# A change to a kernel

A Trainium2 kernel in Tile. Each change is traced through the code before it is run; then its result is given, and at the end why.

## The inputs

From the reference program:

~~~python
D_MODEL = 1024
BATCH = 1
SEQ = 1024
DEPTH = 2
N_MIXERS = 2
N_A_LAYERS = (DEPTH + 1) // 2
N_B_LAYERS = DEPTH // 2
NORM_EPS = 1e-5
D_FF = 4 * D_MODEL
N_MOD = 6
S5_WIDTH = D_MODEL
S5_GROUP = 16
S5_GROUPS = S5_WIDTH // S5_GROUP
S5_STATE = 64
S5_CHUNK = 128
S5_DT_MIN = 0.001
S5_DT_MAX = 0.1
M2_D_INNER = 2 * D_MODEL
M2_HEADDIM = 64
M2_HEADS = M2_D_INNER // M2_HEADDIM
M2_GROUPS = 4
M2_HPG = M2_HEADS // M2_GROUPS
M2_STATE = 128
M2_CONV = 4
M2_CHUNK = 128
M2_CONV_DIM = M2_D_INNER + 2 * M2_GROUPS * M2_STATE
M2_IN_DIM = M2_D_INNER + M2_CONV_DIM + M2_HEADS
M2_DT_MIN = 0.001
M2_DT_MAX = 0.1
kernel_name = 'hybrid_s5_ssd_adaln_trunk'
~~~

The reference program's inputs, by name, type and shape:

~~~text
x: float32 [1, 1024, 1024]
c: float32 [1, 1024]
ada_w: float32 [2, 1024, 6144]
ada_b: float32 [2, 6144]
norm_mix_g: float32 [2, 1024]
norm_mlp_g: float32 [2, 1024]
mlp_w1: float32 [2, 1024, 4096]
mlp_w2: float32 [2, 4096, 1024]
s5_w_in: float32 [1, 1024, 1024]
s5_lambda_re: float32 [1, 64, 64]
s5_lambda_im: float32 [1, 64, 64]
s5_log_dt: float32 [1, 64]
s5_b_re: float32 [1, 64, 64, 16]
s5_b_im: float32 [1, 64, 64, 16]
s5_c_re: float32 [1, 64, 16, 64]
s5_c_im: float32 [1, 64, 16, 64]
s5_d: float32 [1, 1024]
s5_w_glu: float32 [1, 1024, 2048]
s5_b_glu: float32 [1, 2048]
m2_w_in: float32 [1, 1024, 5152]
m2_conv_w: float32 [1, 4, 3072]
m2_conv_b: float32 [1, 3072]
m2_dt_bias: float32 [1, 32]
m2_a_log: float32 [1, 32]
m2_d: float32 [1, 32]
m2_norm_g: float32 [1, 2048]
m2_w_out: float32 [1, 2048, 1024]
final_norm_g: float32 [1024]
~~~

## The kernel

This version passes the check below.

~~~python
import math
import struct
from contextlib import ExitStack
from types import SimpleNamespace
import concourse.bass as bass
import concourse.tile as tile
from concourse import mybir
from concourse.masks import make_identity
from concourse._compat import with_exitstack
F32 = mybir.dt.float32
F32R = mybir.dt.float32r
I32 = mybir.dt.int32
AF = mybir.ActivationFunctionType
ALU = mybir.AluOpType
PSUM = bass.MemoryType.PSUM
DRAM = bass.MemoryType.DRAM
P = 128
D = 1024
L = 1024
HT = 512
KT = D // P
EPS = 1e-5
MAGIC = 12582912.0
TWO_PI = 6.283185
C_ADAB = 0
C_GMIX = 96
C_GMLP = 112
C_GFIN = 128
C_BGLU = 136
C_CONVW = 152
C_CONVB = 248
C_D = 272
C_NG = 288
C_N = 304
def bits(v):
    return struct.unpack("I", struct.pack("f", v))[0]
def unbits(v):
    return struct.unpack("f", struct.pack("I", v))[0]
def half_of(half):
    return slice(half * HT, half * HT + HT)
def blk(i, n=P):
    return slice(i * n, i * n + n)
def psum(K):
    K.turn += 1
    if K.wide and K.turn % 7 >= 4:
        return K.pw.tile([P, 512], F32, tag="pw", name="pd")
    return K.ps.tile([P, 512], F32, tag="ps", name="pd")
def psw(K):
    return K.pw.tile([P, 512], F32, tag="pw", name="pm")
def tmp(K, name):
    return K.tmp.tile([P, 512], F32, tag="t", bufs=6, name=name)
def split(K, hi, lo, src):
    K.nc.scalar.copy(hi, src)
    K.nc.vector.tensor_tensor(lo, src, hi.bitcast(F32), op=ALU.subtract)
def unit(K, src):
    raw = K.raw.tile([P, 1024], F32, tag="raw", name="raw")
    K.nc.sync.dma_start(raw, src)
    hi = K.wt.tile([P, 1024], F32R, tag="whi", name="whi")
    lo = K.wt.tile([P, 1024], F32R, tag="wlo", name="wlo")
    split(K, hi, lo, raw)
    return hi, lo
def mm3(K, ps, terms):
    n = len(terms)
    for i, (wh, wl, xh, xl) in enumerate(terms):
        K.nc.tensor.matmul(ps, wh, xh, start=i == 0, stop=False)
        K.nc.tensor.matmul(ps, wh, xl, start=False, stop=False)
        K.nc.tensor.matmul(ps, wl, xh, start=False, stop=i == n - 1)
def project(K, u, h, half):
    p = psum(K)
    wh, wl = u
    mm3(K, p, [(wh[:, blk(k)], wl[:, blk(k)], *h[k][half]) for k in range(KT)])
    return p
def rsqrt(K, y, v):
    V = K.nc.vector
    n = v.shape[1]
    i = K.tmp.tile([P, n], I32, tag="rsi", name="rsi")
    t = K.tmp.tile([P, n], F32, tag="rst", name="rst")
    V.tensor_scalar(i, v.bitcast(I32), 1, None, op0=ALU.logical_shift_right)
    V.tensor_scalar(i, i, -1, 0x5F3759DF, op0=ALU.mult, op1=ALU.add)
    yy = i.bitcast(F32)
    for _ in range(3):
        V.scalar_tensor_tensor(t, yy, -0.5, yy, op0=ALU.mult, op1=ALU.mult)
        V.tensor_tensor(t, t, v, op=ALU.mult)
        V.scalar_tensor_tensor(y, t, 1.5, yy, op0=ALU.add, op1=ALU.mult)
        yy = y
def pss(K):
    return K.pss.tile([P, 512], F32, tag="pss", name="pn")
def spread(K, y, bank=pss):
    pb = bank(K)
    for j in range(4):
        K.nc.tensor.matmul(pb[:, blk(j)], y[:, j:j + 1].to_broadcast([P, P]), K.ident, start=True, stop=True)
    return pb
def rstd_half(K, xs, bank=pss):
    nc = K.nc
    ss = K.tmp.tile([P, 512], F32, tag="ss", bufs=1, name="ss")
    for k, xa in enumerate(xs):
        if k == 0:
            nc.scalar.activation(ss, xa, AF.Square)
        else:
            sq = tmp(K, "sq")
            nc.scalar.activation(sq, xa, AF.Square)
            nc.vector.tensor_tensor(ss, ss, sq, op=ALU.add)
    pt = pss(K)
    for j in range(4):
        nc.tensor.matmul(pt[:, j:j + 1], ss[:, blk(j)], K.ones, start=True, stop=True)
    v = K.tmp.tile([P, 4], F32, tag="rsv", name="rsv")
    nc.vector.tensor_scalar(v, pt[:, 0:4], 1.0 / D, EPS, op0=ALU.mult, op1=ALU.add)
    y = K.tmp.tile([P, 4], F32, tag="rsy", name="rsy")
    rsqrt(K, y, v)
    return spread(K, y, bank)
def rstd_first(K, x, load):
    nc = K.nc
    pr = [psw(K), psw(K)]
    for k in range(KT):
        load(k)
        for f in range(2):
            sq = tmp(K, "sq")
            nc.scalar.activation(sq, x[k][f], AF.Square)
            nc.tensor.matmul(pr[f][0:1], K.ones, sq, start=k == 0, stop=k == KT - 1)
    row = K.wt.tile([P, 1024], F32, tag="whi", name="row")
    for f in range(2):
        nc.scalar.copy(row[0:1, half_of(f)], pr[f][0:1])
    pt = pss(K)
    for j in range(8):
        nc.tensor.matmul(pt[:, j:j + 1], row[0:1, blk(j)], K.ones[0:1], start=True, stop=True)
    v = K.tmp.tile([P, 8], F32, tag="rfv", name="rfv")
    nc.vector.tensor_scalar(v, pt[:, 0:8], 1.0 / D, EPS, op0=ALU.mult, op1=ALU.add)
    y = K.tmp.tile([P, 8], F32, tag="rfy", name="rfy")
    rsqrt(K, y, v)
    return [spread(K, y[:, f * 4:f * 4 + 4], b) for f, b in ((0, psw), (1, pss))]
def norm_half(K, x, h, half, G, sh):
    pb = rstd_half(K, [x[k][half] for k in range(KT)])
    h_half(K, h, half)
    for k in range(KT):
        norm_tile(K, x[k][half], h[k][half], pb, G[:, k:k + 1], sh[:, k:k + 1])
def norm_tile(K, x, h, pb, G, sh):
    nc = K.nc
    t = tmp(K, "nt")
    hi, lo = h
    nc.vector.scalar_tensor_tensor(t, x, G, pb, op0=ALU.mult, op1=ALU.mult)
    nc.scalar.activation(hi, t, AF.Identity, bias=sh)
    nc.vector.scalar_tensor_tensor(lo, t, sh, hi.bitcast(F32), op0=ALU.add, op1=ALU.subtract)
def h_tile(K, k, half, s, dtype=F32R):
    nm = f"h{k}{half}{'hl'[s]}"
    return K.hp.tile([P, HT], dtype, tag=nm, name=nm)
def h_half(K, h, half):
    for k in range(KT):
        h[k][half] = (h_tile(K, k, half, 0), h_tile(K, k, half, 1))
def h_new():
    return [[None, None] for _ in range(KT)]
def x_tiles(pool, order=range(KT)):
    x = h_new()
    for k in order:
        for f in range(2):
            x[k][f] = pool.tile([P, HT], F32, tag=f"x{k}{f}", name=f"x{k}{f}")
    return x
def x_load(K, x, src):
    for k in range(KT):
        for f in range(2):
            K.nc.sync.dma_start(x[k][f], src[k, :, half_of(f)])
def together(main, other, ratio):
    for _ in main:
        for _ in range(ratio):
            next(other, None)
def drain(gen):
    for _ in gen:
        pass
def mod_setup(K, c):
    nc = K.nc
    t = K.raw.tile([P, 1024], F32, tag="raw", name="craw")
    nc.sync.dma_start(t, c.to_broadcast([P, D]))
    K.cond = K.const.tile([P, D], F32, name="cond")
    nc.scalar.activation(K.cond, t, AF.Tanh, scale=0.5)
    nc.vector.scalar_tensor_tensor(K.cond, K.cond, 1.0, t, op0=ALU.add, op1=ALU.mult)
    cc, tc = K.tmp.tile([P, 8], F32, tag="cc", name="cc"), K.tmp.tile([P, 8], F32, tag="ct", name="ct")
    nc.sync.dma_start(cc, K.io.ccol)
    nc.scalar.activation(tc, cc, AF.Tanh, scale=0.5)
    K.condc = K.const.tile([P, 8], F32, name="condc")
    nc.vector.scalar_tensor_tensor(K.condc, tc, 1.0, cc, op0=ALU.add, op1=ALU.mult)
    K.mod = K.const.tile([P, 96], F32, name="mod")
    K.G = K.const.tile([P, 32], F32, name="G")
def mod_block(K, ada, i, j):
    nc = K.nc
    o = i * 48 + j * 8
    acc = K.tmp.tile([P, 8], F32, tag="macc", name="macc")
    for k in range(8):
        mod_dot(K, ada[i, j * 8 + k], acc[:, k:k + 1])
        if k < 7:
            yield
    m = K.mod[:, o:o + 8]
    nc.vector.scalar_tensor_tensor(
        m, acc, 0.5, K.cst[:, C_ADAB + o:C_ADAB + o + 8], op0=ALU.mult, op1=ALU.add
    )
    if j in (1, 4):
        s = i * 2 + (j == 4)
        g0 = (C_GMLP if j == 4 else C_GMIX) + i * 8
        nc.vector.scalar_tensor_tensor(
            K.G[:, s * 8:s * 8 + 8], m, 1.0, K.cst[:, g0:g0 + 8], op0=ALU.add, op1=ALU.mult
        )
    yield
def mod_dot(K, w, acc):
    r = K.raw.tile([P, 1024], F32, tag="raw", name="ada")
    K.nc.sync.dma_start(r, w)
    K.nc.vector.scalar_tensor_tensor(r, r, 1.0, K.cond, op0=ALU.mult, op1=ALU.mult, accum_out=acc)
def mod_first(K, ada, k):
    V = K.nc.vector
    pm = psw(K)
    for j in range(2):
        r = K.raw.tile([P, 1024], F32, tag="raw", name="ada")
        K.nc.sync.dma_start(r, ada[j * 8 + k])
        for i in range(KT):
            K.nc.tensor.matmul(
                pm[:, j:j + 1], r[:, blk(i)], K.condc[:, i:i + 1], start=i == 0, stop=i == KT - 1
            )
    m = K.mod[:, k:16:8]
    V.scalar_tensor_tensor(m, pm[:, 0:2], 0.5, K.cst[:, C_ADAB + k:C_ADAB + 16:8], op0=ALU.mult, op1=ALU.add)
    V.scalar_tensor_tensor(
        K.G[:, k:k + 1], K.mod[:, 8 + k:9 + k], 1.0, K.cst[:, C_GMIX + k:C_GMIX + k + 1], op0=ALU.add, op1=ALU.mult
    )
def mod_gate(K, ada, k):
    V = K.nc.vector
    acc = K.tmp.tile([P, 1], F32, tag="mac1", name="mac1")
    mod_dot(K, ada[0, 16 + k], acc)
    m = K.mod[:, 16 + k:17 + k]
    V.scalar_tensor_tensor(m, acc, 0.5, K.cst[:, C_ADAB + 16 + k:C_ADAB + 17 + k], op0=ALU.mult, op1=ALU.add)
    V.tensor_scalar(K.g1h[:, k:k + 1], m, 0.5, None, op0=ALU.mult)
def mods(K, ada, i, js):
    for j in js:
        yield from mod_block(K, ada, i, j)
def modv(K, i, j):
    return K.mod[:, i * 48 + j * 8:i * 48 + j * 8 + 8]
def mlp(K, apool, x, h, w1, w2, g2, mid):
    nc = K.nc
    for fg in range(8):
        us = [unit(K, w1[fg * 4 + i]) for i in range(4)]
        a = {}
        for f in range(2):
            for i in range(4):
                p = project(K, us[i], h, f)
                r, sq = tmp(K, "r"), tmp(K, "sq")
                hi = apool.tile([P, HT], F32R, tag="ah", name="ah", bufs=8)
                lo = apool.tile([P, HT], F32R, tag="al", name="al", bufs=8)
                nc.scalar.activation(r, p, AF.Relu)
                nc.scalar.activation(hi, r, AF.Square)
                nc.vector.tensor_tensor(sq, r, r, op=ALU.mult)
                nc.vector.tensor_tensor(lo, sq, hi.bitcast(F32), op=ALU.subtract)
                a[f, i] = (hi, lo)
        yield
        us = [unit(K, w2[fg, i]) for i in range(4)]
        for f in range(2):
            for m in range(KT):
                accumulate(K, us, a, f, m, x, g2)
            if fg == 7:
                mid(f)
        yield
def accumulate(K, us, a, f, m, x, gate, to=None):
    p = psum(K)
    wh, wl = us[m // 2]
    o = (m % 2) * 4
    mm3(K, p, [(wh[:, blk(o + k)], wl[:, blk(o + k)], *a[f, k]) for k in range(4)])
    o = (to or x)[m][f]
    K.nc.vector.scalar_tensor_tensor(o, p, gate[:, m:m + 1], x[m][f], op0=ALU.mult, op1=ALU.add)
def exp_acc(K, pool, x, n, minus_one=False):
    V = K.nc.vector
    def T(nm, dt=F32):
        return pool.tile([P, n], dt, tag=f"ea_{nm}{n}", bufs=1, name=f"ea_{nm}")
    xc, k, r, p, ki = T("xc"), T("k"), T("r"), T("p"), T("ki", I32)
    e = T(f"e{int(minus_one)}")
    V.tensor_scalar(xc, x, -87.0, 88.0, op0=ALU.max, op1=ALU.min)
    V.tensor_scalar(k, xc, 1.4426950408889634, MAGIC, op0=ALU.mult, op1=ALU.add)
    V.tensor_scalar(k, k, MAGIC, None, op0=ALU.subtract)
    V.scalar_tensor_tensor(r, k, -0.693359375, xc, op0=ALU.mult, op1=ALU.add)
    V.scalar_tensor_tensor(r, k, 2.12194440e-4, r, op0=ALU.mult, op1=ALU.add)
    fact = [1.0 / math.factorial(i) for i in range(9)]
    V.tensor_scalar(p, r, fact[8], fact[7], op0=ALU.mult, op1=ALU.add)
    for i in range(6, 0, -1):
        V.tensor_tensor(p, p, r, op=ALU.mult)
        V.tensor_scalar(p, p, fact[i], None, op0=ALU.add)
    V.tensor_tensor(p, p, r, op=ALU.mult)
    V.tensor_scalar(k, k, 127.0, None, op0=ALU.add)
    V.tensor_copy(ki, k)
    V.tensor_scalar(ki, ki, 23, None, op0=ALU.logical_shift_left)
    s = ki.bitcast(F32)
    V.tensor_tensor(p, p, s, op=ALU.mult)
    V.tensor_tensor(e, p, s, op=ALU.add)
    if not minus_one:
        return e
    m1 = T("m1")
    V.scalar_tensor_tensor(m1, s, -1.0, p, op0=ALU.add, op1=ALU.add)
    return e, m1
def sines(K, out, t, turn, bias, u):
    V = K.nc.vector
    V.tensor_scalar(u, t, turn, MAGIC, op0=ALU.add, op1=ALU.add)
    V.scalar_tensor_tensor(u, u, MAGIC, t, op0=ALU.subtract, op1=ALU.subtract)
    K.nc.scalar.activation(out, u, AF.Sin, bias=bias, scale=-TWO_PI)
def s5_tables(K, keep, pool, lam):
    nc, V, S = K.nc, K.nc.vector, SimpleNamespace()
    def T(nm, n=64):
        return pool.tile([P, n], F32, name=nm, tag=nm, bufs=1)
    def KT_(nm, n=64):
        return keep.tile([P, n], F32, name=nm, tag=nm, bufs=1)
    Lm = pool.tile([P, 3, 64], F32, name="lam", tag="lam", bufs=1)
    nc.sync.dma_start(Lm, lam.rearrange("a p g -> p a g"))
    re, im, ld = Lm[:, 0], Lm[:, 1], Lm[:, 2]
    o = {}
    for nm, top, bot in (("1", 0.25, 0.0), ("2", 0.5, 0.25)):
        t, b = KT_("o" + nm, 1), KT_("b" + nm, 1)
        V.memset(t[0:64], top)
        V.memset(t[64:128], bot)
        V.tensor_scalar(b, t, TWO_PI, None, op0=ALU.mult)
        o[nm] = (t, b)
    S.sgn, S.nsgn, S.quarter = KT_("sgn", 1), KT_("nsgn", 1), KT_("quarter", 1)
    V.memset(S.sgn[0:64], 1.0)
    V.memset(S.sgn[64:128], -1.0)
    V.tensor_scalar(S.nsgn, S.sgn, -TWO_PI, None, op0=ALU.mult)
    V.memset(S.quarter, TWO_PI / 4)
    dt = exp_acc(K, pool, ld, 64)
    a, th = T("a"), T("th")
    V.tensor_tensor(a, re, dt, op=ALU.mult)
    V.tensor_tensor(th, im, dt, op=ALU.mult)
    m1, em1 = exp_acc(K, pool, a, 64, minus_one=True)
    k, rt = T("thk"), T("rt")
    V.tensor_scalar(k, th, 1 / (2 * math.pi), MAGIC, op0=ALU.mult, op1=ALU.add)
    V.tensor_scalar(k, k, MAGIC, None, op0=ALU.subtract)
    c1 = 6.28125
    c2 = unbits(bits(2 * math.pi - c1) & 0xFFFFF000)
    c3 = 2 * math.pi - c1 - c2
    V.scalar_tensor_tensor(rt, k, -c1, th, op0=ALU.mult, op1=ALU.add)
    V.scalar_tensor_tensor(rt, k, -c2, rt, op0=ALU.mult, op1=ALU.add)
    V.scalar_tensor_tensor(rt, k, -c3, rt, op0=ALU.mult, op1=ALU.add)
    V.tensor_scalar(rt, rt, 1 / (2 * math.pi), None, op0=ALU.mult)
    mag = pool.tile([P, 64, 9], F32, name="mag", tag="mag", bufs=1)
    V.memset(mag[:, :, 0], 1.0)
    V.tensor_copy(mag[:, :, 1], m1)
    for j in range(2, 9):
        V.tensor_tensor(mag[:, :, j], mag[:, :, j - 1], m1, op=ALU.mult)
    S.rho = KT_("rho")
    V.tensor_copy(S.rho, mag[:, :, 8])
    it = pool.tile([P, 132], I32, name="iti", tag="iti", bufs=1)
    nc.gpsimd.iota(it, pattern=[[1, 132]], base=0, channel_multiplier=0)
    S.iota = KT_("iota", 132)
    V.tensor_copy(S.iota, it)
    ph = pool.tile([P, 64, 9], F32, name="ph", tag="ph", bufs=1)
    V.tensor_tensor(
        ph,
        S.iota[:, 0:9].unsqueeze(1).to_broadcast([P, 64, 9]),
        rt.unsqueeze(2).to_broadcast([P, 64, 9]),
        op=ALU.mult,
    )
    S.R = []
    for nm in "12":
        r = keep.tile([P, 64, 9], F32, name="R" + nm, tag="R" + nm, bufs=1)
        u = pool.tile([P, 64, 9], F32, name="su", tag="su", bufs=1)
        sines(K, r, ph, *o[nm], u)
        V.tensor_tensor(r, r, mag, op=ALU.mult)
        S.R.append(r)
    S.phi, kk = KT_("phi"), T("phik")
    V.tensor_scalar(kk, rt, 8.0, MAGIC, op0=ALU.mult, op1=ALU.add)
    V.tensor_scalar(kk, kk, MAGIC, None, op0=ALU.subtract)
    V.scalar_tensor_tensor(S.phi, rt, 8.0, kk, op0=ALU.mult, op1=ALU.subtract)
    s2, nr, ni = T("s2"), T("nr"), T("ni")
    nc.scalar.activation(s2, rt, AF.Sin, scale=TWO_PI / 2)
    nc.scalar.activation(ni, rt, AF.Sin, scale=TWO_PI)
    V.tensor_tensor(s2, s2, s2, op=ALU.mult)
    V.tensor_tensor(s2, s2, m1, op=ALU.mult)
    V.scalar_tensor_tensor(nr, s2, -2.0, em1, op0=ALU.mult, op1=ALU.add)
    V.tensor_tensor(ni, ni, m1, op=ALU.mult)
    den, t = T("den"), T("dent")
    V.tensor_tensor(den, re, re, op=ALU.mult)
    V.tensor_tensor(t, im, im, op=ALU.mult)
    V.tensor_tensor(den, den, t, op=ALU.add)
    V.reciprocal(den, den)
    S.q = []
    for x1, y1, op in ((nr, ni, ALU.add), (ni, nr, ALU.subtract)):
        q, t2 = KT_(f"q{len(S.q)}"), T(f"qt{len(S.q)}")
        V.tensor_tensor(q, x1, re, op=ALU.mult)
        V.tensor_tensor(t2, y1, im, op=ALU.mult)
        V.tensor_tensor(q, q, t2, op=op)
        V.tensor_tensor(q, q, den, op=ALU.mult)
        S.q.append(q)
    S.d = KT_("s5d")
    nc.sync.dma_start(S.d[0:16], K.io.s5_d)
    return S
def s5_gen(K, S, pool, outp, m):
    nc, V, io = K.nc, K.nc.vector, K.io
    def TT(o, a, b, op):
        V.tensor_tensor(o, a, b, op=op)
    def T(shape, tag, bufs=1):
        return pool.tile(shape, F32, name=tag, tag=tag, bufs=bufs)
    def O(shape, tag, bufs=2):
        return outp.tile(shape, F32, name=tag, tag=tag, bufs=bufs)
    BC = T([P, 4, 8, 16], "BC")
    nc.sync.dma_start(BC, io.s5_bc[m])
    Bs, Cs = BC[:, 0:2], BC[:, 2:4]
    gs = blk(m, 8)
    q = [t[:, gs].unsqueeze(2).to_broadcast([P, 8, 16]) for t in S.q]
    bb = T([P, 2, 8, 16], "bb")
    for i, op in ((0, ALU.subtract), (1, ALU.add)):
        bt = T([P, 8, 16], "bt")
        TT(bb[:, i], Bs[:, 0], q[i], ALU.mult)
        TT(bt, Bs[:, 1], q[1 - i], ALU.mult)
        TT(bb[:, i], bb[:, i], bt, op)
    V.tensor_scalar(Cs, Cs, S.sgn, None, op0=ALU.mult)
    def cplx(out, X, Y1, Y2):
        sh = [P, 8, 16, 8]
        t = T(sh, "ct")
        TT(out, X[:, 0].unsqueeze(3).to_broadcast(sh), Y1.unsqueeze(2).to_broadcast(sh), ALU.mult)
        TT(t, X[:, 1].unsqueeze(3).to_broadcast(sh), Y2.unsqueeze(2).to_broadcast(sh), ALU.mult)
        TT(out, out, t, ALU.add)
    R1, R2 = [r[:, gs, :] for r in S.R]
    G = SimpleNamespace()
    ET = T([P, 8, 16, 8], "ET")
    cplx(ET, bb, R1[:, :, 7::-1], R2[:, :, 7::-1])
    G.Fa = O([P, 8, 16, 8], "Fa")
    cplx(G.Fa, Cs, R1[:, :, 1:9], R2[:, :, 1:9])
    G.Fb = O([P, 8, 16, 8], "Fb")
    nc.sync.dma_start(G.Fb[0:64], G.Fa[64:128])
    nc.sync.dma_start(G.Fb[64:128], G.Fa[0:64])
    F0 = T([P, 8, 16], "F0")
    nc.scalar.copy(F0[0:64], Cs[0:64, 0])
    nc.scalar.copy(F0[64:128], Cs[64:128, 1])
    G.E = O([P, 8, 192], "E")
    kp = K.raw.tile([P, 1024], F32, tag="raw", name="kp")[0:16].rearrange("p (t g h) -> p t g h", t=8, g=8)
    p0 = psw(K)
    for g in range(8):
        nc.tensor.matmul(p0[0:16, blk(g, 16)], ET[:, g, :, 7], F0[:, g], start=True, stop=True)
    dI = T([16, 8, 16], "dI")
    TT(
        dI,
        K.ident[0:16, 0:16].unsqueeze(1).to_broadcast([16, 8, 16]),
        S.d[0:16, gs].unsqueeze(2).to_broadcast([16, 8, 16]),
        ALU.mult,
    )
    TT(kp[:, 0], dI, p0[0:16, 0:128].rearrange("p (g h) -> p g h", g=8), ALU.add)
    for qd in range(2):
        qs = blk(qd, 4)
        pe, pk = psum(K), psum(K)
        for g in range(4):
            gg = qd * 4 + g
            nc.tensor.transpose(pe[:, blk(g)], ET[:, gg].rearrange("p h s -> p (h s)"), K.ident)
            nc.tensor.matmul(
                pk[0:16, blk(g)], ET[:, gg, :, 7], G.Fa[:, gg].rearrange("p h t -> p (h t)"), start=True, stop=True
            )
        pe3 = pe.rearrange("p (g s) -> p g s", g=4)
        nc.scalar.copy(G.E[:, qs, 0:128], pe3)
        nc.scalar.copy(G.E[:, qs, 128:192], pe3[:, :, 0:64])
        pk4 = pk[0:16, :].rearrange("p (g h t) -> p t g h", g=4, t=8)
        for t in range(7):
            nc.scalar.copy(kp[:, t + 1, qs, :], pk4[:, t])
    ks = K.kscr[m % 2]
    row = ks[:, :, 0:1024]
    skew = bass.AP(tensor=row.tensor, offset=row.offset, ap=[[8 * 2048, 16], [2048 + 128, 8], [1, 1024]])
    nc.sync.dma_start(skew, kp.rearrange("p t g h -> p (t g h)").unsqueeze(1).to_broadcast([16, 8, 1024]))
    M = K.wt.tile([P, 1024], F32, tag="whi", name="M")
    nc.sync.dma_start(M, row.rearrange("h s x -> (h s) x"))
    G.M = O([P, 8, 16, 8], "Mp")
    nc.scalar.copy(G.M, M.rearrange("p (t g h) -> p g h t", t=8, g=8))
    t, u = T([P, 8, 128], "tph"), T([P, 8, 128], "su")
    for g in range(8):
        nc.scalar.activation(t[:, g, :], S.iota[:, 0:128], AF.Identity, scale=S.phi[:, m * 8 + g:m * 8 + g + 1])
    V.tensor_scalar(u, t, MAGIC, None, op0=ALU.add)
    V.scalar_tensor_tensor(u, u, MAGIC, t, op0=ALU.subtract, op1=ALU.subtract)
    G.co = K.wt.tile([P, 1024], F32, tag="wlo", name="co").rearrange("p (g c) -> p g c", g=8)
    G.si = K.wt.tile([P, 1024], F32, tag="whi", name="si").rearrange("p (g c) -> p g c", g=8)
    nc.scalar.activation(G.si, u, AF.Sin, scale=S.nsgn)
    nc.scalar.activation(t, u, AF.Abs)
    nc.scalar.activation(G.co, t, AF.Sin, scale=-TWO_PI, bias=S.quarter)
    return G
def s5_uproj(K, h, w):
    nc = K.nc
    for m in range(KT):
        u = unit(K, w[m])
        us = K.raw.tile([P, 1024], F32, tag="raw", name="us").rearrange("p (s c) -> p s c", s=8)
        for f in range(2):
            p = project(K, u, h, f)
            nc.scalar.copy(us[:, :, blk(f, 64)], p.rearrange("p (c s) -> p s c", s=8))
        nc.sync.dma_start(K.uscr[m], us)
        yield
def s5_main(K, S, G, m):
    nc, V = K.nc, K.nc.vector
    def TT(o, a, b, op):
        V.tensor_tensor(o, a, b, op=op)
    def quad(t):
        return t.rearrange("p (g c) -> p g c", g=4)
    U = K.wt.tile([P, 1024], F32, tag="wlo", name="U").rearrange("p (g c) -> p g c", g=8)
    nc.sync.dma_start(U, K.uscr[m].rearrange("(g h) s c -> (h s) g c", h=16))
    for qd in range(2):
        g0 = m * 8 + qd * 4
        qs = blk(qd, 4)
        p1, p2 = psw(K), psw(K)
        for g in range(4):
            gg = qd * 4 + g
            nc.tensor.matmul(p1[:, blk(g)], G.E[:, gg, 0:128], U[:, gg, :], start=True, stop=True)
            nc.tensor.matmul(p2[:, blk(g)], G.E[:, gg, 64:192], U[:, gg, :], start=True, stop=True)
        qa, qb = quad(tmp(K, "qa")), quad(tmp(K, "qb"))
        TT(qa, quad(p1), G.co[:, qs], ALU.mult)
        TT(qb, quad(p2), G.si[:, qs], ALU.mult)
        TT(qa, qa, qb, ALU.add)
        for g in range(4):
            V.tensor_tensor_scan(
                qb[:, g, :], S.rho[:, g0 + g:g0 + g + 1].to_broadcast([P, 128]), qa[:, g, :], 0.0,
                op0=ALU.mult, op1=ALU.add,
            )
        r1, r2 = quad(tmp(K, "r1")), quad(tmp(K, "r2"))
        TT(r1, qb, G.co[:, qs], ALU.mult)
        TT(r2, qb, G.si[:, qs], ALU.mult)
        py = psw(K)
        for g in range(4):
            gg = qd * 4 + g
            o = py[:, blk(g)]
            later = py[:, g * P + 1:g * P + P]
            nc.tensor.matmul(o, G.M[:, gg].rearrange("p h t -> p (h t)"), U[:, gg, :], start=True, stop=False)
            for F, r in ((G.Fa, r1), (G.Fb, r2)):
                nc.tensor.matmul(
                    later, F[:, gg].rearrange("p h t -> p (h t)"), r[:, g, 0:127], start=False, stop=F is G.Fb
                )
        gy = tmp(K, "gy")
        nc.scalar.activation(gy, py, AF.Gelu_apprx_tanh)
        nc.sync.dma_start(K.gscr[m, qs].rearrange("g h t c -> (h t) g c"), quad(gy))
        yield
def s5_gather(K, g, m):
    nc, V = K.nc, K.nc.vector
    t = K.raw.tile([P, 1024], F32, tag="raw", name="gfm").rearrange("p (t c) -> p t c", t=8)
    nc.sync.dma_start(t, K.gscr[m].rearrange("g h t c -> (g h) t c"))
    for f in range(2):
        g[m][f] = (h_tile(K, m, f, 0), h_tile(K, m, f, 1))
        hi, lo = [a.rearrange("p (c t) -> p t c", t=8) for a in g[m][f]]
        src = t[:, :, blk(f, 64)]
        nc.scalar.copy(hi, src)
        V.tensor_tensor(lo, src, hi.bitcast(F32), op=ALU.subtract)
def glu(K, x, g, w, ada, mid):
    nc, V = K.nc, K.nc.vector
    bg = K.cst[:, C_BGLU:C_BGLU + 16]
    for mg in range(4):
        us = [unit(K, w[i]) for i in (2 * mg, 8 + 2 * mg, 2 * mg + 1, 9 + 2 * mg)]
        for i in range(2):
            mod_gate(K, ada, 2 * mg + i)
        for f in range(2):
            for i in range(2):
                m = 2 * mg + i
                pv = project(K, us[2 * i], g, f)
                pg = project(K, us[2 * i + 1], g, f)
                t, y = tmp(K, "gt"), tmp(K, "gv")
                nc.scalar.activation(t, pg, AF.Tanh, bias=K.bgh[:, m:m + 1], scale=0.5)
                V.tensor_scalar(t, t, 1.0, K.g1h[:, m:m + 1], op0=ALU.add, op1=ALU.mult)
                V.scalar_tensor_tensor(y, pv, bg[:, m:m + 1], t, op0=ALU.add, op1=ALU.mult)
                V.tensor_tensor(x[m][f], x[m][f], y, op=ALU.add)
            if mg == 3:
                mid(f)
        yield
def ssd_setup(K, keep, pool, h):
    nc, V, S, io = K.nc, K.nc.vector, SimpleNamespace(), K.io
    def TT(o, a, b, op):
        V.tensor_tensor(o, a, b, op=op)
    def T(nm, sh=(P, 256), dt=F32):
        return pool.tile(list(sh), dt, name=nm, tag=nm, bufs=1)
    def KP(nm, sh=(P, 256)):
        return keep.tile(list(sh), F32, name=nm, tag=nm, bufs=1)
    S.tri = KP("tri", (P, P))
    V.memset(S.tri, 1.0)
    nc.gpsimd.affine_select(
        S.tri, S.tri, pattern=[[1, P]], compare_op=ALU.is_ge, fill=0.0, base=0, channel_multiplier=-1
    )
    ones = T("ones", (P, P))
    V.memset(ones, 1.0)
    raw, wh, wl = T("wdt"), T("wdth", dt=F32R), T("wdtl", dt=F32R)
    nc.sync.dma_start(raw, io.w_dt)
    split(K, wh, wl, raw)
    al = T("al", (P, 32))
    nc.sync.dma_start(al, io.a_log.to_broadcast([P, 32]))
    db = T("db", (32, 1))
    nc.sync.dma_start(db, io.dt_bias)
    dtf = T("dtf", (32, 1024))
    for f in range(2):
        p = psum(K)
        mm3(K, p[0:32], [(wh[:, blk(k, 32)], wl[:, blk(k, 32)], *h[k][f]) for k in range(KT)])
        nc.scalar.activation(dtf[:, half_of(f)], p[0:32], AF.Identity, bias=db)
    pt = psum(K)
    for c in range(8):
        nc.tensor.transpose(pt[:, blk(c, 32)], dtf[:, blk(c)], K.ident[0:32, 0:32])
    v, na = T("v"), T("na")
    V.tensor_copy(v, pt[:, 0:256])
    V.tensor_scalar(na, v, -1.0, None, op0=ALU.mult)
    TT(na, na, v, ALU.min)
    e = exp_acc(K, pool, na, 256)
    z, z2, p = T("z"), T("z2"), T("pp")
    V.tensor_scalar(z, e, 2.0, None, op0=ALU.add)
    V.reciprocal(z, z)
    TT(z, z, e, ALU.mult)
    TT(z2, z, z, ALU.mult)
    V.tensor_scalar(p, z2, 2.0 / 17, 2.0 / 15, op0=ALU.mult, op1=ALU.add)
    for n in (13, 11, 9, 7, 5, 3, 1):
        TT(p, p, z2, ALU.mult)
        V.tensor_scalar(p, p, 2.0 / n, None, op0=ALU.add)
    TT(p, p, z, ALU.mult)
    S.dt = KP("dt")
    V.scalar_tensor_tensor(S.dt, v, 0.0, p, op0=ALU.max, op1=ALU.add)
    ea = exp_acc(K, pool, al, 32)
    V.tensor_scalar(ea, ea, -1.0, None, op0=ALU.mult)
    adt = T("adt")
    w = [P, 8, 32]
    TT(
        adt.rearrange("p (c h) -> p c h", c=8), S.dt.rearrange("p (c h) -> p c h", c=8),
        ea.unsqueeze(1).to_broadcast(w), ALU.mult,
    )
    pc, pr = psum(K), psum(K)
    nc.tensor.matmul(pc[:, 0:256], S.tri, adt, start=True, stop=True)
    nc.tensor.matmul(pc[:, 256:512], ones, adt, start=True, stop=True)
    for i in range(2):
        nc.tensor.matmul(pr[:, blk(i)], adt[:, blk(i)], S.tri, start=True, stop=True)
    S.cs, S.ncs, S.cdec, S.ddt = KP("cs"), KP("ncs"), KP("cdec"), KP("ddt")
    V.tensor_copy(S.cs, pc[:, 0:256])
    V.tensor_scalar(S.ncs, S.cs, -1.0, None, op0=ALU.mult)
    nc.scalar.activation(S.cdec, pc[:, 256:512], AF.Exp)
    TT(S.ddt, pc[:, 256:512], S.cs, ALU.subtract)
    nc.scalar.activation(S.ddt, S.ddt, AF.Exp)
    TT(S.ddt, S.ddt, S.dt, ALU.mult)
    rows = T("rows")
    nc.scalar.copy(rows, pr[:, 0:256])
    for i in range(2):
        nc.sync.dma_start(K.csr[blk(i), :], rows[:, blk(i)])
    return S
def ssd_proj(K, pool, h, g):
    nc, V, io = K.nc, K.nc.vector, K.io
    for i in [16 + g, 20 + g] + [g * 4 + j for j in range(4)]:
        u = unit(K, io.w_xbc[i])
        cr = pool.tile([P, 3 + L], F32, tag="cr", name="cr", bufs=2)
        acc = pool.tile([P, L], F32, tag="cacc", name="cacc", bufs=2)
        V.memset(cr[:, 0:3], 0.0)
        for f in range(2):
            p = project(K, u, h, f)
            nc.scalar.copy(cr[:, 3 + f * HT:3 + f * HT + HT], p)
            nc.scalar.activation(
                acc[:, half_of(f)], p, AF.Identity, scale=K.cw[:, i, 3:4], bias=K.cb[:, i:i + 1]
            )
        for t in range(3):
            V.scalar_tensor_tensor(acc, cr[:, t:t + L], K.cw[:, i, t:t + 1], acc, op0=ALU.mult, op1=ALU.add)
        for f in range(2):
            a = acc[:, half_of(f)]
            th = tmp(K, "cth")
            nc.scalar.activation(th, a, AF.Tanh)
            V.scalar_tensor_tensor(a, th, 1.0, a, op0=ALU.add, op1=ALU.mult)
        nc.sync.dma_start(K.xscr[i], acc)
        yield
    for j in range(4):
        u = unit(K, io.w_z[g * 4 + j])
        for f in range(2):
            p = project(K, u, h, f)
            th, zs = tmp(K, "zth"), tmp(K, "zs")
            nc.scalar.activation(th, p, AF.Tanh, scale=0.5)
            V.scalar_tensor_tensor(zs, th, 1.0, p, op0=ALU.add, op1=ALU.mult)
            nc.sync.dma_start(K.zscr[g * 4 + j, :, half_of(f)], zs)
        yield
def ssd_group(K, S, pool, g):
    nc, V = K.nc, K.nc.vector
    dcol = K.cst[:, C_D:C_D + 16]
    def TT(o, a, b, op):
        V.tensor_tensor(o, a, b, op=op)
    def T(nm, sh, bufs=1):
        return pool.tile(sh, F32, name=nm, tag=nm, bufs=bufs)
    prev = None
    for c in range(8):
        tk = blk(c)
        c0 = c * 32 + g * 8
        hc = slice(c0, c0 + 8)
        gj = slice(g * 4, g * 4 + 4)
        xs, zs, bc = T("xs", [P, 4, P], 2), T("zl", [P, 4, P], 2), T("bc", [P, 2, P], 2)
        cb = T("csb", [P, 8, P], 1)
        nc.sync.dma_start(bc, K.xscr[16 + g:24:4, :, tk].rearrange("j p t -> p j t"))
        nc.sync.dma_start(cb, K.csr[hc, :].unsqueeze(0).to_broadcast([P, 8, P]))
        nc.sync.dma_start(xs, K.xscr[gj, :, tk].rearrange("j p t -> p j t"))
        nc.sync.dma_start(zs, K.zscr[gj, :, tk].rearrange("j p t -> p j t"))
        px, pb = psw(K), psw(K)
        for j in range(4):
            nc.tensor.transpose(px[:, blk(j)], xs[:, j, :], K.ident)
        nc.tensor.transpose(pb[:, 0:128], bc[:, 0, :], K.ident)
        nc.tensor.matmul(pb[:, 128:256], bc[:, 0, :], bc[:, 1, :], start=True, stop=True)
        bt, cm = T("bt", [P, P]), T("cm", [P, P])
        nc.scalar.copy(bt, pb[:, 0:128])
        TT(cm, pb[:, 128:256], S.tri, ALU.mult)
        Lm = T("L", [P, 8, P], 2)
        for r in range(8):
            if r < K.nact:
                nc.scalar.activation(Lm[:, r, :], cb[:, r, :], AF.Relu, bias=S.cs[:, c0 + r:c0 + r + 1], scale=-1.0)
            else:
                V.tensor_scalar(Lm[:, r, :], cb[:, r, :], S.ncs[:, c0 + r:c0 + r + 1], 0.0, op0=ALU.add, op1=ALU.min)
        if K.nact:
            nc.scalar.activation(Lm[:, 0:K.nact, :], Lm[:, 0:K.nact, :], AF.Exp, scale=-1.0)
        if K.nact < 8:
            nc.scalar.activation(Lm[:, K.nact:8, :], Lm[:, K.nact:8, :], AF.Exp)
        TT(Lm, Lm, cm.unsqueeze(1).to_broadcast([P, 8, P]), ALU.mult)
        px3 = px.rearrange("p (r q) -> p r q", r=8)
        w = [P, 8, 64]
        xdt, dx = T("xdt", w, 2), T("dx", w)
        TT(xdt, px3, S.dt[:, hc].unsqueeze(2).to_broadcast(w), ALU.mult)
        TT(dx, px3, S.ddt[:, hc].unsqueeze(2).to_broadcast(w), ALU.mult)
        py = psw(K)
        for r in range(8):
            o = (r % 2) * 64
            nc.tensor.matmul(py[o:o + 64, blk(r // 2)], xdt[:, r, :], Lm[:, r, :], start=True, stop=True)
        y = T("y", [P, 4, P], 1)
        for j in range(4):
            V.scalar_tensor_tensor(
                y[:, j, :], xs[:, j, :], dcol[:, g * 4 + j:g * 4 + j + 1], py[:, blk(j)], op0=ALU.mult, op1=ALU.add
            )
        if c > 0:
            ec = T("ec", [P, 4, P])
            nc.scalar.activation(ec[0:64], cb[0:64, 0:8:2, :], AF.Exp)
            nc.scalar.activation(ec[64:128], cb[64:128, 1:8:2, :], AF.Exp)
            po = psw(K)
            for j in range(4):
                nc.tensor.matmul(po[:, blk(j)], prev[:, blk(j)], bc[:, 1, :], start=True, stop=True)
            TT(ec, ec, po.rearrange("p (j t) -> p j t", j=4), ALU.mult)
            TT(y, y, ec, ALU.add)
        yz = T("yz", [P, 4, P], 2)
        TT(yz, y, zs, ALU.mult)
        nc.sync.dma_start(K.yscr[gj, :, tk].rearrange("j p t -> p j t"), yz)
        sq = T("ysq", [P, 512])
        nc.scalar.activation(sq, yz.rearrange("p j t -> p (j t)"), AF.Square)
        pq = psw(K)
        for j in range(4):
            nc.tensor.matmul(pq[:, 0:1], sq[:, blk(j)], K.ones, start=j == 0, stop=j == 3)
        V.tensor_copy(K.ssq[:, g * 8 + c:g * 8 + c + 1], pq[:, 0:1])
        if c < 7:
            pst = psw(K)
            nc.tensor.matmul(pst, bt, dx.rearrange("p r q -> p (r q)"), start=True, stop=True)
            new = T("st", [P, 512], 2)
            if c == 0:
                nc.scalar.copy(new, pst)
            else:
                TT(
                    new.rearrange("p (r q) -> p r q", r=8), prev.rearrange("p (r q) -> p r q", r=8),
                    S.cdec[:, hc].unsqueeze(2).to_broadcast(w), ALU.mult,
                )
                TT(new, new, pst, ALU.add)
            prev = new
        yield
def ssd_out(K, x, g, gate, to=None, mid=None):
    nc, V = K.nc, K.nc.vector
    ng = K.cst[:, C_NG:C_NG + 16]
    us = [unit(K, K.io.w_out[g * 4 + i]) for i in range(4)]
    v = K.tmp.tile([P, 8], F32, tag="ov", name="ov")
    y = K.tmp.tile([P, 8], F32, tag="oy", name="oy")
    V.tensor_scalar(v, K.ssq[:, blk(g, 8)], 1.0 / 512, 4 * EPS, op0=ALU.mult, op1=ALU.add)
    rsqrt(K, y, v)
    a = {}
    for f in range(2):
        pb = spread(K, y[:, f * 4:f * 4 + 4])
        for j in range(4):
            yr = tmp(K, "yr")
            nc.sync.dma_start(yr, K.yscr[g * 4 + j, :, half_of(f)])
            V.scalar_tensor_tensor(yr, yr, ng[:, g * 4 + j:g * 4 + j + 1], pb, op0=ALU.mult, op1=ALU.mult)
            a[f, j] = (h_tile(K, j, f, 0), h_tile(K, j, f, 1))
            split(K, *a[f, j], yr)
        yield
    for f in range(2):
        for m in range(KT):
            accumulate(K, us, a, f, m, x, gate, to)
            if m % 4 == 3:
                yield
        if mid:
            mid(f)
@with_exitstack
def trunk(ctx: ExitStack, tc: tile.TileContext, io, out):
    nc = tc.nc
    K = SimpleNamespace(nc=nc, tc=tc, io=io, turn=0, wide=False, nact=8)
    def perm(name, **kw):
        return ctx.enter_context(tc.tile_pool(name=name, **kw))
    K.const = perm("const", bufs=1)
    K.tmp = perm("tmp", bufs=2)
    K.raw = perm("raw", bufs=4)
    K.wt = perm("wt", bufs=5)
    K.ps = perm("ps", bufs=4, space=PSUM)
    K.pw = perm("pw", bufs=3, space=PSUM)
    K.pss = perm("pss", bufs=1, space=PSUM)
    K.hp = perm("hp", bufs=1)
    dr = perm("dr", bufs=1, space=DRAM)
    def scr(name, shape):
        return dr.tile(shape, F32, name=name)
    K.uscr = scr("uscr", [8, P, 8, 128])
    K.kscr = [scr(f"kscr{i}", [16, 8, 2048]) for i in range(2)]
    K.gscr = scr("gscr", [8, 8, 16, 8, 128])
    K.csr = scr("csr", [256, P])
    K.xscr = scr("xscr", [24, P, L])
    K.zscr = scr("zscr", [16, P, L])
    K.yscr = scr("yscr", [16, P, L])
    K.rscr = scr("rscr", [8, P, L])
    def right(name):
        return tc.alloc_tile_pool(name=name, bufs=1, side="right", reuse_waits="tile")
    def mlp_pools(s):
        ap = right("a" + s)
        for t in ("ah", "al"):
            ap.tile([P, HT], F32R, tag=t, name=t, bufs=8)
        return ap, right("x" + s)
    K.cst = K.const.tile([P, C_N], F32, name="cst")
    nc.sync.dma_start(K.cst, io.cst)
    mod_setup(K, io.c)
    K.ident = K.const.tile([P, P], F32, name="ident")
    make_identity(nc, K.ident)
    K.ones = K.const.tile([P, 1], F32, name="ones")
    nc.vector.memset(K.ones, 1.0)
    K.g1h = K.const.tile([P, 8], F32, name="g1h")
    K.bgh = K.const.tile([P, 8], F32, name="bgh")
    nc.vector.tensor_scalar(K.bgh, K.cst[:, C_BGLU + 8:C_BGLU + 16], 0.5, None, op0=ALU.mult)
    conv = K.const.tile([P, 120], F32, name="conv")
    nc.vector.tensor_scalar(conv, K.cst[:, C_CONVW:C_CONVW + 120], 0.5, None, op0=ALU.mult)
    K.cw = conv[:, 0:96].rearrange("p (i t) -> p i t", t=4)
    K.cb = conv[:, 96:120]
    K.ssq = K.const.tile([P, 32], F32, name="ssq")
    K.wide = True
    keep5 = right("keep5")
    xp = right("x0")
    x0 = [xp.tile([P, 1024], F32, tag=f"x0{k}", name=f"x0{k}") for k in range(KT)]
    x = [[t[:, half_of(f)] for f in range(2)] for t in x0]
    t5 = right("tab5")
    pb = rstd_first(K, x, lambda k: nc.sync.dma_start(x0[k], io.x[k]))
    S = s5_tables(K, keep5, t5, io.lam)
    t5.release()
    h = h_new()
    for f in range(2):
        h_half(K, h, f)
    for k in range(KT):
        mod_first(K, io.ada0, k)
        for f in range(2):
            norm_tile(K, x[k][f], h[k][f], pb[f], K.G[:, k:k + 1], K.mod[:, k:k + 1])
    xp.release()
    main5 = right("main5")
    gen5 = right("gen5")
    z = tmp(K, "kz")
    nc.vector.memset(z, 0.0)
    for ks in K.kscr:
        nc.sync.dma_start(ks.rearrange("h s (r x) -> (h s) r x", r=4), z.unsqueeze(1).to_broadcast([P, 4, 512]))
    K.wide = False
    g = h_new()
    up = s5_uproj(K, h, io.s5_w_in)
    G = {}
    def ahead(m):
        if m < 8:
            next(up)
            G[m] = s5_gen(K, S, gen5, main5, m)
    ahead(0)
    ahead(1)
    for m in range(8):
        drain(s5_main(K, S, G[m], m))
        ahead(m + 2)
        if m >= 6:
            for i in range(4 * (m - 6), 4 * (m - 6) + 4):
                s5_gather(K, g, i)
    gen5.release()
    main5.release()
    keep5.release()
    K.wide = True
    ap, xa = mlp_pools("0")
    x = x_tiles(xa, range(KT - 1, -1, -1))
    x_load(K, x, io.x)
    h = h_new()
    mod0 = mods(K, io.ada, 0, (3, 4, 5))
    for _ in glu(K, x, g, io.s5_w_glu, io.ada, lambda f: norm_half(K, x, h, f, K.G[:, 8:16], modv(K, 0, 3))):
        for _ in range(6):
            next(mod0, None)
    drain(mod0)
    mod1 = mods(K, io.ada, 1, (0, 1, 2, 3, 4, 5))
    h1 = h_new()
    def mid(f):
        norm_half(K, x, h1, f, K.G[:, 16:24], modv(K, 1, 0))
        for k in range(KT):
            nc.sync.dma_start(K.rscr[k, :, half_of(f)], x[k][f])
    for _ in mlp(K, ap, x, h, io.w1[0], io.w2[0], modv(K, 0, 5), mid):
        for _ in range(4):
            next(mod1, None)
    drain(mod1)
    xa.release()
    ap.release()
    K.wide = False
    h = h1
    keep1 = right("keep1")
    cp = right("conv")
    pr = ssd_proj(K, cp, h, 0)
    for _ in range(4):
        next(pr)
    t1 = right("tab1")
    S = ssd_setup(K, keep1, t1, h)
    t1.release()
    sp = right("ssd")
    drain(pr)
    for gr in range(3):
        pr = ssd_proj(K, cp, h, gr + 1)
        together(ssd_group(K, S, sp, gr), pr, 1)
        drain(pr)
    x = [[h_tile(K, 4 + m % 4, f, m // 4, F32) for f in range(2)] for m in range(KT)]
    x_load(K, x, K.rscr)
    g1 = modv(K, 1, 2)
    outs = (s for gr in range(3) for s in ssd_out(K, x, gr, g1))
    together(ssd_group(K, S, sp, 3), outs, 2)
    drain(outs)
    sp.release()
    cp.release()
    keep1.release()
    K.wide = True
    ap, xa = mlp_pools("1")
    x1 = x_tiles(xa)
    h = h_new()
    drain(ssd_out(K, x, 3, g1, x1, lambda f: norm_half(K, x1, h, f, K.G[:, 24:32], modv(K, 1, 3))))
    def final(f):
        pb = rstd_half(K, [x1[k][f] for k in range(KT)])
        for k in range(KT):
            t = tmp(K, "ot")
            gf = K.cst[:, C_GFIN + k:C_GFIN + k + 1]
            nc.vector.scalar_tensor_tensor(t, x1[k][f], gf, pb, op0=ALU.mult, op1=ALU.mult)
            nc.sync.dma_start(out[k, :, half_of(f)], t)
    drain(mlp(K, ap, x1, h, io.w1[1], io.w2[1], modv(K, 1, 5), final))
    xa.release()
    ap.release()
def layout(i):
    import numpy as np
    def units(w):
        m = w.shape[1] // P
        return w.reshape(KT, P, m, P).transpose(2, 1, 0, 3).reshape(m, P, 1024)
    def pairs(w):
        n = w.shape[0] // 512
        return w.reshape(n, 4, P, 4, 2, P).transpose(0, 3, 2, 4, 1, 5).reshape(n, 4, P, 1024)
    def cols(v):
        return v.reshape(-1, P).T
    def both(a):
        return np.concatenate([a, a], axis=0)
    def states(re, im):
        o = np.stack([both(re.transpose(1, 0, 2)), both(im.transpose(1, 0, 2))], 1)
        return o.reshape(P, 2, 8, 8, 16).transpose(2, 0, 1, 3, 4)
    w_in = i["m2_w_in"][0]
    small = [
        cols(i["ada_b"]), cols(i["norm_mix_g"]), cols(i["norm_mlp_g"]), cols(i["final_norm_g"]),
        cols(i["s5_b_glu"][0]),
        i["m2_conv_w"][0].reshape(4, 24, P).transpose(2, 1, 0).reshape(P, 96),
        cols(i["m2_conv_b"][0]), cols(np.repeat(i["m2_d"][0], 64)), cols(i["m2_norm_g"][0]),
    ]
    a = {
        "x": i["x"][0].T.reshape(KT, P, L),
        "c": i["c"],
        "ccol": cols(i["c"][0]),
        "ada0": units(i["ada_w"][0][:, :2048]),
        "ada": i["ada_w"].transpose(0, 2, 1).reshape(2, 48, P, D),
        "cst": np.concatenate(small, axis=1),
        "lam": np.stack([
            both(i["s5_lambda_re"][0].T), both(i["s5_lambda_im"][0].T),
            np.broadcast_to(i["s5_log_dt"][0][None], (P, 64)),
        ]),
        "s5_bc": np.concatenate([
            states(i["s5_b_re"][0], i["s5_b_im"][0]),
            states(i["s5_c_re"][0].transpose(0, 2, 1), i["s5_c_im"][0].transpose(0, 2, 1)),
        ], axis=2),
        "s5_d": i["s5_d"][0].reshape(64, 16).T,
        "s5_w_in": units(i["s5_w_in"][0]),
        "s5_w_glu": units(i["s5_w_glu"][0]),
        "w1": np.stack([units(w) for w in i["mlp_w1"]]),
        "w2": np.stack([pairs(w) for w in i["mlp_w2"]]),
        "w_z": units(w_in[:, :2048]),
        "w_xbc": units(w_in[:, 2048:5120]),
        "w_dt": w_in[:, 5120:].reshape(KT, P, 32).transpose(1, 0, 2).reshape(P, 256),
        "w_out": pairs(i["m2_w_out"][0]).reshape(16, P, 1024),
        "dt_bias": i["m2_dt_bias"][0].reshape(32, 1),
        "a_log": i["m2_a_log"],
    }
    return {k: np.ascontiguousarray(v) for k, v in a.items()}
def kernel(**inputs):
    import numpy as _np
    import concourse.bacc as _bacc
    from concourse.bass_utils import run_bass_kernel_spmd as _run
    nc = _bacc.Bacc("TRN2", target_bir_lowering=False, num_devices=1)
    arrays = layout({k: _np.asarray(v) for k, v in inputs.items()})
    io = SimpleNamespace()
    for name, a in arrays.items():
        setattr(io, name, nc.dram_tensor(f"in_{name}", a.shape, mybir.dt.from_np(a.dtype), kind="ExternalInput").ap())
    out = nc.dram_tensor("out", (KT, P, L), F32, kind="ExternalOutput").ap()
    with tile.TileContext(nc) as tc:
        trunk(tc, io, out)
    r = _run(nc, [{f"in_{k}": v for k, v in arrays.items()}], core_ids=[0])
    return _np.ascontiguousarray(r.results[0]["out"].reshape(D, L).T)[None]
~~~

## The check

Each version is built for the chip and then run in the instruction-level simulator with its race detector on. The run must end, and the outputs must be finite and agree with the reference within bounds. A version can fail by a data race, a semaphore race, a deadlock, NaN or inf, wrong values, a read of memory that it has not written, or a refusal by the build. The simulator fills memory that was never written with NaN and refuses most reads of bytes that still belong to an earlier tile. Tile gives a tile its slot at its first write; tiles of one tag take their slots in the order in which the code first writes them, while other ready work may be reordered; a deadlock over slots is found when the kernel is built.

## Change 1, to the kernel above

~~~diff
--- before.py
+++ after.py
@@ -117,12 +117,7 @@
             sq = tmp(K, "sq")
             nc.scalar.activation(sq, x[k][f], AF.Square)
             nc.tensor.matmul(pr[f][0:1], K.ones, sq, start=k == 0, stop=k == KT - 1)
-    row = K.wt.tile([P, 1024], F32, tag="whi", name="row")
-    for f in range(2):
-        nc.scalar.copy(row[0:1, half_of(f)], pr[f][0:1])
-    pt = pss(K)
-    for j in range(8):
-        nc.tensor.matmul(pt[:, j:j + 1], row[0:1, blk(j)], K.ones[0:1], start=True, stop=True)
+    pt = columns(K, pr, 8)
     v = K.tmp.tile([P, 8], F32, tag="rfv", name="rfv")
     nc.vector.tensor_scalar(v, pt[:, 0:8], 1.0 / D, EPS, op0=ALU.mult, op1=ALU.add)
     y = K.tmp.tile([P, 8], F32, tag="rfy", name="rfy")
@@ -134,12 +129,13 @@
     for k in range(KT):
         norm_tile(K, x[k][half], h[k][half], pb, G[:, k:k + 1], sh[:, k:k + 1])
 def norm_tile(K, x, h, pb, G, sh):
-    nc = K.nc
     t = tmp(K, "nt")
+    K.nc.vector.scalar_tensor_tensor(t, x, G, pb, op0=ALU.mult, op1=ALU.mult)
+    shift_split(K, t, h, sh)
+def shift_split(K, t, h, sh):
     hi, lo = h
-    nc.vector.scalar_tensor_tensor(t, x, G, pb, op0=ALU.mult, op1=ALU.mult)
-    nc.scalar.activation(hi, t, AF.Identity, bias=sh)
-    nc.vector.scalar_tensor_tensor(lo, t, sh, hi.bitcast(F32), op0=ALU.add, op1=ALU.subtract)
+    K.nc.scalar.activation(hi, t, AF.Identity, bias=sh)
+    K.nc.vector.scalar_tensor_tensor(lo, t, sh, hi.bitcast(F32), op0=ALU.add, op1=ALU.subtract)
 def h_tile(K, k, half, s, dtype=F32R):
     nm = f"h{k}{half}{'hl'[s]}"
     return K.hp.tile([P, HT], dtype, tag=nm, name=nm)
@@ -202,21 +198,30 @@
     r = K.raw.tile([P, 1024], F32, tag="raw", name="ada")
     K.nc.sync.dma_start(r, w)
     K.nc.vector.scalar_tensor_tensor(r, r, 1.0, K.cond, op0=ALU.mult, op1=ALU.mult, accum_out=acc)
-def mod_first(K, ada, k):
-    V = K.nc.vector
-    pm = psw(K)
-    for j in range(2):
+def columns(K, rows, n):
+    nc = K.nc
+    row = K.wt.tile([P, 1024], F32, tag="whi", name="row")
+    for f, r in enumerate(rows):
+        nc.scalar.copy(row[0:1, half_of(f)], r[0:1])
+    pt = pss(K)
+    for j in range(n):
+        nc.tensor.matmul(pt[:, j:j + 1], row[0:1, blk(j)], K.ones[0:1], start=True, stop=True)
+    return pt
+def mod_first(K, ada, j):
+    nc, V = K.nc, K.nc.vector
+    rows = [psum(K), psum(K)]
+    for k in range(KT):
         r = K.raw.tile([P, 1024], F32, tag="raw", name="ada")
-        K.nc.sync.dma_start(r, ada[j * 8 + k])
-        for i in range(KT):
-            K.nc.tensor.matmul(
-                pm[:, j:j + 1], r[:, blk(i)], K.condc[:, i:i + 1], start=i == 0, stop=i == KT - 1
+        nc.sync.dma_start(r, ada[j, k])
+        for f in range(2):
+            nc.tensor.matmul(
+                rows[f][0:1], K.condc[:, k:k + 1], r[:, half_of(f)], start=k == 0, stop=k == KT - 1
             )
-    m = K.mod[:, k:16:8]
-    V.scalar_tensor_tensor(m, pm[:, 0:2], 0.5, K.cst[:, C_ADAB + k:C_ADAB + 16:8], op0=ALU.mult, op1=ALU.add)
-    V.scalar_tensor_tensor(
-        K.G[:, k:k + 1], K.mod[:, 8 + k:9 + k], 1.0, K.cst[:, C_GMIX + k:C_GMIX + k + 1], op0=ALU.add, op1=ALU.mult
-    )
+    pt = columns(K, rows, 8)
+    js = slice(j * 8, j * 8 + 8)
+    V.scalar_tensor_tensor(K.mod[:, js], pt[:, 0:8], 0.5, K.cst[:, C_ADAB:C_ADAB + 16][:, js], op0=ALU.mult, op1=ALU.add)
+    if j:
+        V.scalar_tensor_tensor(K.G[:, 0:8], K.mod[:, js], 1.0, K.cst[:, C_GMIX:C_GMIX + 8], op0=ALU.add, op1=ALU.mult)
 def mod_gate(K, ada, k):
     V = K.nc.vector
     acc = K.tmp.tile([P, 1], F32, tag="mac1", name="mac1")
@@ -293,14 +298,12 @@
     V.tensor_scalar(u, t, turn, MAGIC, op0=ALU.add, op1=ALU.add)
     V.scalar_tensor_tensor(u, u, MAGIC, t, op0=ALU.subtract, op1=ALU.subtract)
     K.nc.scalar.activation(out, u, AF.Sin, bias=bias, scale=-TWO_PI)
-def s5_tables(K, keep, pool, lam):
+def s5_tables(K, keep, pool, Lm):
     nc, V, S = K.nc, K.nc.vector, SimpleNamespace()
     def T(nm, n=64):
         return pool.tile([P, n], F32, name=nm, tag=nm, bufs=1)
     def KT_(nm, n=64):
         return keep.tile([P, n], F32, name=nm, tag=nm, bufs=1)
-    Lm = pool.tile([P, 3, 64], F32, name="lam", tag="lam", bufs=1)
-    nc.sync.dma_start(Lm, lam.rearrange("a p g -> p a g"))
     re, im, ld = Lm[:, 0], Lm[:, 1], Lm[:, 2]
     o = {}
     for nm, top, bot in (("1", 0.25, 0.0), ("2", 0.5, 0.25)):
@@ -813,16 +816,21 @@
     x0 = [xp.tile([P, 1024], F32, tag=f"x0{k}", name=f"x0{k}") for k in range(KT)]
     x = [[t[:, half_of(f)] for f in range(2)] for t in x0]
     t5 = right("tab5")
+    Lm = t5.tile([P, 3, 64], F32, name="lam", tag="lam", bufs=1)
+    nc.sync.dma_start(Lm, io.lam.rearrange("a p g -> p a g"))
     pb = rstd_first(K, x, lambda k: nc.sync.dma_start(x0[k], io.x[k]))
-    S = s5_tables(K, keep5, t5, io.lam)
-    t5.release()
+    mod_first(K, io.ada0, 1)
+    for f in range(2):
+        for k in range(KT):
+            nc.vector.scalar_tensor_tensor(x[k][f], x[k][f], K.G[:, k:k + 1], pb[f], op0=ALU.mult, op1=ALU.mult)
+    mod_first(K, io.ada0, 0)
     h = h_new()
     for f in range(2):
         h_half(K, h, f)
-    for k in range(KT):
-        mod_first(K, io.ada0, k)
-        for f in range(2):
-            norm_tile(K, x[k][f], h[k][f], pb[f], K.G[:, k:k + 1], K.mod[:, k:k + 1])
+        for k in range(KT):
+            shift_split(K, x[k][f], h[k][f], K.mod[:, k:k + 1])
+    S = s5_tables(K, keep5, t5, Lm)
+    t5.release()
     xp.release()
     main5 = right("main5")
     gen5 = right("gen5")
@@ -937,7 +945,7 @@
         "x": i["x"][0].T.reshape(KT, P, L),
         "c": i["c"],
         "ccol": cols(i["c"][0]),
-        "ada0": units(i["ada_w"][0][:, :2048]),
+        "ada0": i["ada_w"][0][:, :2048].reshape(KT, P, 2, D).transpose(2, 0, 1, 3),
         "ada": i["ada_w"].transpose(0, 2, 1).reshape(2, 48, P, D),
         "cst": np.concatenate(small, axis=1),
         "lam": np.stack([
~~~

### Trace

1. The diff, hunk by hunk.
 - `rstd_first`: the row copy and the eight small matmuls become `columns(K, pr, 8)`. This touches `wt` tag `whi` and `pss`.
 - `norm_tile` is split into a multiply and `shift_split`. Operands are unchanged.
 - `columns` is new: one `whi` tile, one `pss` bank.
 - `mod_first` is rewritten. Its index is now j (shift or scale), with two `psum(K)` rows, eight `raw` loads, `columns`, then writes to `K.mod` and, for j=1, `K.G[:, 0:8]`.
 - `s5_tables` takes `Lm` ready-made.
 - `trunk`: `Lm` is loaded early; then `mod_first(…, 1)`, an in-place scale of x by `pb`, `mod_first(…, 0)`, `shift_split`, and `s5_tables` moved last.
 - `layout`: `ada0` gets shape [2, 8, 128, 1024].

2. Does `columns` compute what the removed block did? In `rstd_first`, `rows` is `pr`, and f runs over 0 and 1. `nc.scalar.copy(row[0:1, half_of(f)], r[0:1])` fills columns 0–511 and 512–1023 of partition 0. Then j = 0..7 reads `row[0:1, blk(j)]`, 128 columns each, all of them written. Each matmul has contraction 1 and output [128, 1] at column j of `pt`. This matches the removed lines, and `pt[:, 0:8]` is fully written before the `tensor_scalar` reads it.

3. Is the arithmetic in the new `mod_first` right? `ada0[j, k][p, d]` equals `ada_w[0][k*128+p, j*1024+d]`, by the reshape to (8, 128, 2, 1024) and the transpose (2, 0, 1, 3). `K.condc[:, k:k + 1]` holds the condition at k*128+p, from `cols`. At k=0 the two matmuls start rows f=0 and f=1; k=3 accumulates; k=7 stops. Each row is [1, 512] fp32, one bank. `columns` then puts output channel j'*128+p at `pt[p, j']`. The bias slice `[:, C_ADAB:C_ADAB + 16][:, js]` picks 0:8 or 8:16, which agrees with `modv` order. Values close.

4. Do `rows` in `mod_first` overlap another open bank? `K.wide` is True and `K.turn` begins at 0. For j=1, turns 1 and 2 give `ps` tiles. For j=0, turn 3 gives `ps` and turn 4 gives `pw`, since 4 % 7 >= 4. The `pw` pool has 3 slots: `pr` used two and `pb[0]` the third. The `pr` tiles are last read by the scalar copies inside the first `columns`, so a `pw` slot is free for turn 4. Each accumulation group has its own bank, so the Trainium skill's warning that a second `first_mm` in one bank × quadrant clears an open group does not bite.

5. The `pss` pool is next: `K.pss = perm("pss", bufs=1, space=PSUM)`. All `pss` tiles share the tag `"pss"` and a single slot. The order of first writes, by the code:
 - (a) `pt` of `columns` in `rstd_first`;
 - (b) `pb[1]`, from `[spread(K, y[...], b) for f, b in ((0, psw), (1, pss))]`;
 - (c) `pt` of `columns` in `mod_first(K, io.ada0, 1)`;
 - (d) `pt` of `columns` in `mod_first(K, io.ada0, 0)`.

 From (a) to (b): `pt` is last read by `nc.vector.tensor_scalar(v, pt[:, 0:8], …)`. `v` feeds `rsqrt`, which gives `y`, which feeds the spread. The release of (a) precedes the need of (b), so this handover is sound.

6. From (b) to (c): what must finish before the slot passes on? The readers of `pb[1]` are now the f=1 trips of `nc.vector.scalar_tensor_tensor(x[k][f], x[k][f], K.G[:, k:k + 1], pb[f], …)`, k = 0..7. They stand after `mod_first(K, io.ada0, 1)` in the code. So (c) can take its first write, `nc.tensor.matmul(pt[:, j:j + 1], row[0:1, blk(j)], …)` with j=0, only after all eight of these.

7. Can those readers run before (c)? Each takes `K.G[:, k:k + 1]`. For columns 0:8, the writer is `V.scalar_tensor_tensor(K.G[:, 0:8], K.mod[:, js], 1.0, …)` under `if j:` in that same `mod_first` call. It reads `K.mod[:, 8:16]`, written by the line whose input is `pt[:, 0:8]`, which is tile (c). The chain closes on itself:
 - (c) needs the slot of `pb[1]`;
 - that slot needs the f=1 scale of x to finish;
 - the scale needs `K.G`;
 - `K.G` needs `K.mod[:, 8:16]`;
 - that needs (c).

8. Could reordering break the ring? Tiles of one tag are first written in code order, so (c) cannot precede (b). If it did, `pb[1]` would still have to come after (c) in the slot, contrary to that order. Moving the readers earlier is barred by the read-after-write on `K.G`. No other line writes `K.G[:, 0:8]` earlier: `mod_block` is not called with i=0, j=1. In the version before, `mod_first` took its `pm` from `psw`, with other slots to rotate through, and did not need the `pss` bank that `pb[1]` held. The ring is new and holds on every schedule.

9. Remaining places, briefly. The f=0 scale reads `pb[0]` in `pw`, whose slot nothing in `mod_first(…, 1)` needs, so only f=1 is caught. From (c) to (d) there would be no ring, because `pt` of (c) is last read by the `K.mod` write.

10. `Lm` is written by its DMA before `s5_tables` reads it, and it stays in `t5` until `t5.release()`. That release still precedes `xp.release()`, the reverse of allocation. Its 768 bytes per partition were in the same pool already. The in-place x write is elementwise with the same pattern, and `shift_split` on x reads the scaled values. `s5_tables` reads nothing from x. These places close.

11. Weighing: values, layout and pools come out right. The one fault is the single `pss` slot held by `pb[1]` while `columns` for the scale wants it, with the release depending on that very result. It is certain and would be met at the build, when slots are scheduled, before any simulation. The forecast is a deadlock.

Verdict before the run: it deadlocks (chance of passing: 3 in 100).

### Result

The version deadlocked.

~~~text
DeadlockException: Deadlock detected!
Tile dI_836 (needed by I-837, InstTensorTensor from kernel.py::390) is waiting for a slot of tag 'dI' (without tag= or offset=, a tile's tag is its name) of pool 'gen5' (bufs=1); all of that tag's slots are held by dI_674.
Tile pn_270 (needed by I-271, InstMatmult from kernel.py::208) is waiting for a slot of tag 'pss' of pool 'pss' (bufs=1); all of that tag's slots are held by pn_228.
Tile BC_797 (needed by I-798, InstDMACopy from kernel.py::396) is waiting for a slot of tag 'BC' (without tag= or offset=, a tile's tag is its name) of pool 'gen5' (bufs=1); all of that tag's slots are held by BC_635.
Tile tph_1124 (needed by I-1126, InstActivation from kernel.py::463) is waiting for a slot of tag 'tph' (without tag= or offset=, a tile's tag is its name) of pool 'gen5' (bufs=1); all of that tag's slots are held by tph_882.
Tile su_883 (needed by I-892, InstTensorScalarPtr from kernel.py::464) is waiting for a slot of tag 'su' (without tag= or offset=, a tile's tag is its name) of pool 'gen5' (bufs=1); all of that tag's slots are held by su_721.
If the tiles on a line above must be live at the same time, raise bufs= for their tag or give some of them another tag.
  line 982, in kernel: with tile.TileContext(nc) as tc:
~~~

## Trying a fix

Steps 5 to 7 already found this ring: `pn_270` is the scale call's `pt`, awaited by the matmul at line 208, and `pn_228` is `pb[1]`, holder of the only `pss` slot. The four `gen5` lines are likely work stalled behind it. The scale's column bank needs another pool.

~~~diff
--- before.py
+++ after.py
@@ -199,10 +199,10 @@
     K.nc.sync.dma_start(r, w)
     K.nc.vector.scalar_tensor_tensor(r, r, 1.0, K.cond, op0=ALU.mult, op1=ALU.mult, accum_out=acc)
-def columns(K, rows, n):
+def columns(K, rows, n, bank=pss):
     nc = K.nc
     row = K.wt.tile([P, 1024], F32, tag="whi", name="row")
     for f, r in enumerate(rows):
         nc.scalar.copy(row[0:1, half_of(f)], r[0:1])
-    pt = pss(K)
+    pt = bank(K)
     for j in range(n):
         nc.tensor.matmul(pt[:, j:j + 1], row[0:1, blk(j)], K.ones[0:1], start=True, stop=True)
@@ -218,5 +218,5 @@
                 rows[f][0:1], K.condc[:, k:k + 1], r[:, half_of(f)], start=k == 0, stop=k == KT - 1
             )
-    pt = columns(K, rows, 8)
+    pt = columns(K, rows, 8, psw)
     js = slice(j * 8, j * 8 + 8)
     V.scalar_tensor_tensor(K.mod[:, js], pt[:, 0:8], 0.5, K.cst[:, C_ADAB:C_ADAB + 16][:, js], op0=ALU.mult, op1=ALU.add)
~~~

The scale's `pt` now takes a `pw` slot that a `pr` row gave up after its scalar copy, while `pb[0]` keeps one of the three. The shift call needs at most a row and its `pt` there beside `pb[0]`, so three slots suffice, and `K.turn` does not move. No PSUM is added. The rest of the change traced as right; what remains is a fault hidden behind the deadlock, perhaps among the overlapping right-side pools. Chance of passing: 87 in 100.

The patched version passed the check.

The run confirms that the ring is gone and that the values agree with the reference; the patched version was not run on a chip. The patch cures the fault for the check without adding order for its own sake. It keeps the whole change, but both `pt` tiles of `mod_first` now share the three `pw` slots, so other `pw` work may wait for them. Giving `pb[1]` a `psw` bank in the return line of `rstd_first` is, by the code, another place to mend. The pass does not settle how the `gen5` lines arose.

## Why change 1 failed

The rule that decides the case is Tile's: a tile takes its slot at its first write, tiles of one tag do so in code order, and a slot passes on only after the last use of the tile in it. With one slot, no use of the old tile may depend on the new one. Before the change, `mod_first` took `pm` from `psw`, so `pb[1]` could keep the `pss` slot until `norm_tile` had read it.

On a chip. The build stops while the instructions are being ordered, so no program exists and nothing reaches a chip.

The trace in hindsight. The forecast of a deadlock was right. Steps 5 to 7 decided it and hold. Recounted: `psum` turns 1 to 3 are in `ps` and turn 4 is in `pw`; `Lm` is 768 bytes per partition; `pss` tiles (a) to (d) stand in that order in the failing version. The message confirms step 6, with a matmul waiting for tag `pss`. The patched version moves (c) and (d) to `pw`, so its pass does not test step 9's handover from (c) to (d) in `pss`; that rests on the code. Step 8's reordering argument was not run separately, but the build found no way round.

To carry over. When a tile is moved onto a tag whose slots are all held, as on this one-slot tag, list the tiles still live there, in PSUM or SBUF alike, and check whether their remaining uses need a value that the new tile produces.
